# A change to a kernel

A Trainium2 kernel in raw Bass. Each change is traced through the code before it is run; then its result is given, and at the end why.

## The inputs

From the reference program:

~~~python
D_MODEL = 1024
BATCH = 1
SEQ = 512
DEPTH = 2
N_MEM = 256
BLOCK_Q = 128
MIX_WIDTH = D_MODEL
MEM_WIDTH = D_MODEL // 4
MAIN_WIDTH = MIX_WIDTH - MEM_WIDTH
MEM_HEADS = 4
MEM_DIM = MEM_WIDTH // MEM_HEADS
MLA_V = 64
MLA_HEADS = MAIN_WIDTH // MLA_V
MLA_NOPE = 64
MLA_ROPE = 32
MLA_QK = MLA_NOPE + MLA_ROPE
Q_LORA = 384
KV_LORA = 256
ROPE_THETA = 10000.0
MAX_POS_OFFSET = 4096
FOX_DIM = 64
FOX_HEADS = MAIN_WIDTH // FOX_DIM
EPS = 1e-6
N_A = (DEPTH + 1) // 2
N_B = DEPTH // 2
A_IN = Q_LORA + KV_LORA + MLA_ROPE + MEM_WIDTH + MIX_WIDTH
B_IN = 3 * MAIN_WIDTH + FOX_HEADS + MEM_WIDTH + MIX_WIDTH
DEPTH_2 = 1
CHUNK = 64
SSD_HEADS = 16
SSD_HEAD_DIM = 64
SSD_INNER = SSD_HEADS * SSD_HEAD_DIM
SSD_GROUPS = 2
SSD_STATE = 128
SSD_CONV = 4
SSD_SCAN_CHUNK = CHUNK
CONV_DIM = SSD_INNER + 2 * SSD_GROUPS * SSD_STATE
SB_HEADS = 16
SB_HEAD_DIM = 64
SB_INNER = SB_HEADS * SB_HEAD_DIM
SB_BLOCK = 128
N_BRANCH = 2
IN_COLS = sum(IN_SIZES)
_drawn_inputs = setup_inputs
def setup_inputs(seed=0):
    out = dict(first_inputs(seed))
    for name, value in second_inputs(seed + 1).items():
        if name != "x":
            out[name + "_2"] = value
    return out
def setup_inputs(seed=0):
    import zlib
    import numpy as np
    out = dict(_drawn_inputs(seed))
    spreads = {}
    factors = {'norm_post': 4.422,
     'mem_norm': 7.424,
     'q_norm_a': 6.038,
     'kv_norm_a': 3.917,
     'b_gate_2': 46.847,
     'conv_b_2': 17.932,
     'd_skip_2': 139.691,
     'norm_pre_2': 4.692,
     'dt_bias_2': 2.819,
     'a_log_2': 3.979,
     'ssd_norm_2': 23.935,
     'norm_post_2': 7.132}
    for name, (base, spread) in spreads.items():
        noise = np.random.default_rng([zlib.crc32(name.encode()), seed]).standard_normal(out[name].shape)
        drawn = base * np.exp(spread * noise) if base else spread * noise
        out[name] = __import__('jax').numpy.asarray(drawn.astype(out[name].dtype))
    for name, factor in factors.items():
        out[name] = (out[name] * factor).astype(out[name].dtype)
    return out
~~~

## The kernel

This version passes the check below. Parts that the changes do not touch are left out, as marked.

~~~python
from contextlib import ExitStack
import numpy as np
import concourse.bass as bass
from concourse import mybir
P = 128
F32 = mybir.dt.float32
I32 = mybir.dt.int32
BF16 = mybir.dt.bfloat16
F32R = mybir.dt.float32r
ALU = mybir.AluOpType
ACT = mybir.ActivationFunctionType
AX = mybir.AxisListType
ds = bass.ds
D = 1024
T = 512
MB = T // P
KD = D // P
N_MEM = 256
MEMB = N_MEM // P
MEM_W, MAIN_W = D // 4, D - D // 4
# ... lines 21 to 25 left out
Q_LORA, KV_LORA = 384, 256
# ... lines 27 to 39 left out
class Count:
    def __init__(self, sem):
        self.sem, self.total = sem, 0
    def take(self, n):
        mark = Mark(self.sem, self.total)
        self.total += n
        return mark
class Mark:
    def __init__(self, sem, base):
        self.sem, self.base = sem, base
    def __call__(self, n):
        return self.sem, n + self.base
class Projection:
    def __init__(self, n, groups, width, pieces, piece0, before, product, dst, func, loop, w, c0,
                 parity, banks_free, evac):
        self.shift = 0
        self.n = n
        self.groups = groups
        self.width = width
        self.pieces = pieces
        self.piece0 = piece0
        self.before = before
        self.turn = (2 if loop else n) * len(pieces)
        self.product = product
        self.dst = dst
        self.func = func
        self.loop = loop
        self.w = w
        self.c0 = c0
        self.parity = parity
        self.banks_free = banks_free
        self.evac = evac
    def done_after(self, k, q, g):
        return self.before + self.groups * q + g + 1 + self.groups * self.turn * k
    def done(self, k, s, g):
        return self.done_after(k, len(self.pieces) * (s + 1) - 1, g)
class Norm:
    def __init__(self, free, gain_in, high_act, src, blocks, norms, parts, gain, stat, sq, root, rinv, scaled, turned, normed):
        self.free = free
        self.gain_in = gain_in
        self.high_act = high_act
        self.src = src
        self.blocks = blocks
        self.norms = norms
        self.parts = parts
        self.gain = gain
        self.stat = stat
        self.sq = sq
        self.root = root
        self.rinv = rinv
        self.scaled = scaled
# ... lines 91 to 98 stand in the diff
        self.add = add
class Attend:
    def __init__(self, heads, width, keys, causal, scale, q, k, v, y0, extra_q, extra_k, staged, headT,
                 headT_out, scores, neg_max, exped, probT, probT_out, attended, weighed):
        self.heads = heads
        self.width = width
        self.keys = keys
        self.causal = causal
        self.scale = scale
        self.q = q
        self.k = k
        self.v = v
        self.y0 = y0
        self.extra_q = extra_q
        self.extra_k = extra_k
        self.staged = staged
        self.headT = headT
        self.headT_out = headT_out
        self.scores = scores
        self.neg_max = neg_max
        self.exped = exped
        self.probT = probT
        self.probT_out = probT_out
        self.attended = attended
        self.weighed = weighed
class Pair:
    def __init__(self, keys, causal, q, k, v, slot, less=None, ready=None, less_ready=None):
        self.keys = keys
        self.causal = causal
        self.q = q
        self.k = k
        self.v = v
        self.slot = slot
        self.less = less
        self.ready = ready
        self.less_ready = less_ready
class Sweep:
    def __init__(self, pairs, scored, lowest, exped, inverse, weights, turned, weights_in, valued, gated, high, low):
        self.pairs = pairs
        self.steps = [(p, b) for p, X in enumerate(pairs) for b in ((3, 0, 2, 1) if X.causal else (0, 1, 2, 3))]
        self.scored = scored
        self.lowest = lowest
        self.exped = exped
        self.inverse = inverse
        self.weights = weights
        self.turned = turned
        self.weights_in = weights_in
        self.valued = valued
        self.gated = gated
        self.high = high
        self.low = low
# ... lines 150 to 162 left out
def build(nc, i, out):
    ctx = ExitStack()
    with ctx:
# ... lines 166 to 169 left out
        bank = [ctx.enter_context(nc.psum_tensor(f"bank{n}", [P, 512], F32)) for n in range(8)]
        h = sb("h", [P, MB, D])
# ... lines 172 to 175 left out
        hn = sb("hn", [P, 2, D])
        junk = sb("junk", [P, D])
        row = sb("row", [P, D])
# ... lines 179 to 189 left out
        stat = sb("stat", [P, 40])
# ... lines 191 to 213 left out
        gate = cut(W0, MB, D)
        L0 = W0 + MB * D
# ... lines 216 to 225 left out
        mem_in = cut(L0 + 2560, MEMB, D)
# ... lines 227 to 236 left out
        f_sum = junk[0:B_H, 0:T]
# ... lines 238 to 243 left out
        c_xd = cut(0, MB - 1, D)
        c_x = cut(6144, MB, D)
        c_xdt = cut(10240, MB, D)
        c_y = cut(14336, MB, D)
        c_B = cut(18432, C_G, MB, C_N)
        c_sc = cut(19456, C_G, MB, P)
        prev = cut(20480, MB - 1, D)
# ... lines 251 to 257 left out
        s_v = cut(10240, MB, D)
# ... lines 259 to 262 left out
        G_PRE = [cut(at, D) for at in (0, 14336, 17920)]
        G_MEM, G_LAT, G_SSD = cut(1024, D), cut(2048, Q_LORA + KV_LORA), cut(24064, D)
# ... lines 265 to 271 left out
        row_in = count("row_in")
        gain_in = count("gain_in")
        gain_first = count("gain_first")
        w_in = [count(f"w_in{n}") for n in range(RAW)]
        w_high, w_rest = count("w_high"), count("w_rest")
        consts = count("consts")
# ... lines 278 to 284 stand in the diff
            "gated", "gated_hi", "gated_lo")}
        pieces = []
        products = [0]
        last_bank = [0, 0]
        def project(w, c0, width, n, groups, product, dst, func=ACT.Copy, loop=False, evac=True, first=0,
                    parity=None, early=0):
# ... lines 291 to 294 left out
            piece0, before = len(pieces), products[0]
# ... lines 296 to 300 left out
            banks_free = C["evac"].total - last_bank[1] if evac else C["evac"].total - early
            last_bank[:] = [(parity + n - 1) % 2, groups if evac else 0]
            return Projection(n=n, groups=groups, width=width, pieces=of_chunk, piece0=piece0, before=before,
                              product=product, dst=dst, func=func, loop=loop, w=w, c0=c0, parity=parity,
                              banks_free=banks_free, evac=C["evac"].take(n * groups) if evac else None)
# ... lines 306 to 317 left out
        def tokens_by(k0=0):
            def product(x, w, kk, g):
                return x[:, k0 + kk, g * P:(g + 1) * P], w
            return product
        def by_tokens(x, w, kk, g):
            return w[:, g * P:min((g + 1) * P, w.shape[1])], x[:, kk, :]
        def to_columns(dst, c0=0):
            def place(S, k, s, g):
                return dst[:, g, ds((2 * k + s) * S.width + c0, S.width)]
            return place
        def project_sp(sp, S):
            def emit(k, s):
                for j, (r0, r) in enumerate(S.pieces):
                    q = s * len(S.pieces) + j
                    p = S.piece0 + q
                    if p >= RAW or not isinstance(k, int) or k:
                        sp.wait_ge(w_rest.sem, p - RAW + 1 + S.turn * k)
                    src = S.w.rearrange("(k p) n -> p k n", p=P)[:, r0:r0 + r, ds(S.c0 + (2 * k + s) * S.width, S.width)]
                    sp.dma_start(w_raw[p % RAW][:, 0:r * S.width].rearrange("p (k n) -> p k n", k=r),
                                 src).then_inc(w_in[p % RAW].sem, 16)
            chunk_turns(sp, S, emit)
# ... lines 339 to 349 left out
        def split_ahead_act(act, S, k, q):
            size = piece_size(S, k, q + 2)
            if size:
                act.wait_ge(C["product"].sem, S.done_after(k, q, S.groups - 1))
                high_part(act, S.piece0 + q + 2, size, S.turn // RAW * 16 * k if S.loop else 0)
        def project_pool(pool, S, early=None):
# ... lines 356 to 365 left out
        def project_pe(pe, S, acts=None, ready=None, between=None):
            if S.banks_free > 0:
                pe.wait_ge(C["evac"].sem, S.banks_free)
            def emit(k, s):
                if S.evac and (s or not isinstance(k, int) or k):
                    pe.wait_ge(*S.evac(S.groups * (s - 1 + 2 * k)))
                for j, (r0, r) in enumerate(S.pieces):
# ... lines 373 to 375 left out
                    if ready and isinstance(k, int) and k == 0 and s == 0:
                        pe.wait_ge(*ready(sum(n for _, n in S.pieces[:j + 1])))
                    wh, wl = (w[p % 2][:, 0:r * S.width].rearrange("p (k n) -> p k n", k=r) for w in (w_hi, w_lo))
                    for g in range(S.groups):
# ... lines 380 to 387 left out
                        mm.then_inc(C["product"].sem, 1)
# ... lines 389 to 391 left out
        def project_act(act, S, take=None, early=None, between=None, freed=None):
            def emit(k, s):
                last = len(S.pieces) - 1
                for j in range(last):
                    split_ahead_act(act, S, k, s * len(S.pieces) + j)
                    if freed and s == S.n - 1:
                        freed(j)
                for g in range(S.groups if S.evac else 0):
                    act.wait_ge(C["product"].sem, S.done(k, s, g))
                    if take:
                        take(k, s, g)
                    else:
                        to = S.dst(S, k, s, g)
                        nc.scalar.activation(to, bank_of(S, s, g)[0:to.shape[0], 0:to.shape[1]],
                                             S.func).then_inc(S.evac.sem, 1)
                if early and s == S.n - 1:
                    early()
                split_ahead_act(act, S, k, s * len(S.pieces) + last)
                if between:
                    between(s)
                if freed and s == S.n - 1:
                    freed(last)
            chunk_turns(act, S, emit)
        norm_stages = []
        def norm_stage(src, blocks, norms, parts, gain, free=None, gain_in=None):
            nn, np_ = len(norms), len(parts)
            norm_stages.append(1)
            return Norm(free=free, gain_in=gain_in, high_act=C["high_act"].take(blocks * 2), src=src, blocks=blocks, norms=norms, parts=parts, gain=gain,
                         stat=norm_stat[:, len(norm_stages) % 3],
                         sq=C["sq"].take(blocks * nn), root=C["root"].take(blocks * nn),
                         rinv=C["rinv"].take(blocks * nn), scaled=C["scaled"].take(blocks * nn),
                         turned=C["turned"].take(blocks * np_), normed=C["normed"].take(blocks * np_))
        def wait_free(eng, N):
            if N.free:
                eng.wait_ge(C["product"].sem, N.free.done_after(0, N.free.n * len(N.free.pieces) - 1,
                                                                N.free.groups - 1))
        def round_act(act, N, m):
            if m == 0:
                wait_free(act, N)
            for p, (a, c0, n, k0, b0) in enumerate(N.parts):
# ... lines 432 to 438 left out
        def norm_act(act, N, ready=None, rounds=True):
            for m in range(N.blocks + rounds):
                norm_act_step(act, N, m, ready, rounds)
        def norm_act_step(act, N, m, ready=None, rounds=True):
            if m < N.blocks:
                if ready:
                    act.wait_ge(*ready(m))
                for a, (c0, width) in enumerate(N.norms):
                    n = m * len(N.norms) + a
                    if n:
                        act.wait_ge(*N.sq(n))
                    nc.scalar.activation(junk[:, 0:width], N.src[:, m, c0:c0 + width], ACT.Square,
                                         accum_out=N.stat[:, n:n + 1]).then_inc(N.sq.sem, 1)
                    act.wait_ge(*N.sq(n + 1))
                    nc.scalar.activation(N.stat[:, 8 + n:9 + n], N.stat[:, n:n + 1], ACT.Sqrt,
                                         bias=eps_t[:, :], scale=1.0 / width).then_inc(N.root.sem, 1)
            if rounds and m:
                round_act(act, N, m - 1)
        def norm_pe(pe, N, ready=None):
            for m in range(N.blocks):
                if ready:
                    pe.wait_ge(*ready(m))
                for p, (a, c0, n, _, b0) in enumerate(N.parts):
# ... lines 462 to 466 left out
                    for c in range(n):
                        mm = nc.tensor.transpose(bank[b0 + m][:, c * P:(c + 1) * P],
                                                 rows[:, c0 + c * P:c0 + (c + 1) * P], ident[:, :])
# ... lines 470 to 473 left out
        def norm_scale(dve, N, m):
            if m == 0:
                dve.wait_ge(*N.gain_in)
            for a, (c0, width) in enumerate(N.norms):
                n = m * len(N.norms) + a
                dve.wait_ge(*N.root(n + 1))
                nc.vector.reciprocal(N.stat[:, 16 + n:17 + n], N.stat[:, 8 + n:9 + n]).then_inc(N.rinv.sem, 1)
            if m >= 2:
                dve.wait_ge(*N.turned((m - 1) * len(N.parts)))
            for a, (c0, width) in enumerate(N.norms):
                n = m * len(N.norms) + a
                dve.wait_ge(*N.rinv(n + 1))
                nc.vector.scalar_tensor_tensor(hn[:, m % 2, c0:c0 + width], N.src[:, m, c0:c0 + width],
                                               N.stat[:, 16 + n:17 + n], N.gain[:, c0:c0 + width],
                                               ALU.mult, ALU.mult).then_inc(N.scaled.sem, 1)
        def norm_dve_step(dve, N, m):
            def collect(m):
                for p, (a, c0, n, k0, b0) in enumerate(N.parts):
# ... lines 492 to 496 left out
            if N.norms and m < N.blocks:
                norm_scale(dve, N, m)
            if m == 1:
                wait_free(dve, N)
            if m:
                collect(m - 1)
# ... lines 503 to 553 stand in the diff
            return Attend(heads=heads, width=width, keys=keys, causal=causal_, scale=scale, q=q, k=k,
                         v=v, y0=y0, extra_q=extra_q, extra_k=extra_k,
                         staged=C["staged"].take(2 * heads), headT=C["headT"].take(2 * heads),
                         headT_out=C["headT_out"].take(2 * heads), scores=C["scores"].take(s),
                         neg_max=C["neg_max"].take(s),
                         exped=C["exped"].take(s), probT=C["probT"].take(s),
                         probT_out=C["probT_out"].take(s), attended=C["attended"].take(s),
                         weighed=C["weighed"].take(s))
        def n_keys(A, b):
            return b + 1 if A.causal else A.keys
        def stage_head(pool, A, k, a):
# ... lines 565 to 568 left out
            for parts, buf, n in ((parts_q, q_in[a], MB), (parts_k, k_in[a], A.keys)):
                for c0, src in parts:
                    ins = nc.gpsimd.tensor_copy(buf[:, 0:n, c0:c0 + src.shape[2]], src)
# ... lines 572 to 673 left out
        def attend_dve(dve, A):
# ... lines 675 to 690 left out
            def weigh(k, j):
# ... lines 692 to 695 left out
                nc.vector.scalar_tensor_tensor(y, bank[7][:, 0:HD], stat[:, 16 + j % 8:17 + j % 8], y,
                                               ALU.mult, ALU.mult).then_inc(A.weighed.sem, 1)
# ... lines 698 to 714 left out
        def sweep_pe(pe, A, turn_in, counts):
# ... lines 716 to 758 left out
            for s in range(steps + 2):
                score(s)
                before, after = counts(s)
# ... lines 762 to 767 left out
        def sweep_act(act, A, between, after):
            steps = len(A.steps)
            def exp(i):
# ... lines 771 to 778 left out
                nc.scalar.activation(w2[i % 4][:, 0:n], src[:, 0:n], ACT.Exp, bias=stat[:, i % 8:i % 8 + 1],
                                     scale=-1.0 if X.less else 1.0,
                                     accum_out=stat[:, 8 + i % 8:9 + i % 8]).then_inc(A.exped.sem, 1)
# ... lines 782 to 798 left out
        def sweep_dve(dve, A, after):
            steps = len(A.steps)
            def lowest(i):
# ... lines 802 to 806 left out
                if X.less:
                    nc.vector.tensor_tensor_reduce(far[i % 2][:, 0:n], bank[2 + i % 4][:, 0:n], X.less(e)[:, 0:n],
                                                   -1.0, 3e38, ALU.add, ALU.min,
                                                   stat[:, i % 8:i % 8 + 1]).then_inc(A.lowest.sem, 1)
# ... lines 811 to 813 left out
            def share(i):
                n = A.item(i)[4] * P
                dve.wait_ge(*A.exped(i + 1))
                nc.vector.reciprocal(stat[:, 16 + i % 8:17 + i % 8],
                                     stat[:, 8 + i % 8:9 + i % 8]).then_inc(A.inverse.sem, 1)
                dve.wait_ge(*A.inverse(i + 1))
                nc.vector.tensor_scalar(w2[i % 4][:, 0:n], w2[i % 4][:, 0:n], stat[:, 16 + i % 8:17 + i % 8], None,
                                        ALU.mult).then_inc(A.weights.sem, 1)
            def weigh(p):
# ... lines 823 to 826 left out
                nc.vector.tensor_tensor(gateT[:, at, :], bank[1][:, :], gateT[:, at, :],
                                        ALU.mult).then_inc(A.gated.sem, 1)
# ... lines 829 to 847 left out
        def head_of(src, stride, c0=0, width=HD, at=0):
# ... lines 849 to 851 left out
        def rows_of(src, stride, c0=0):
# ... lines 853 to 866 left out
        pre = [norm_stage(h, MB, whole, whole_parts, G_PRE[0], gain_in=(params_first.sem, 16))]
# ... lines 868 to 879 left out
        latent = norm_stage(lat, MB, [(0, Q_LORA), (Q_LORA, KV_LORA)],
# ... lines 881 to 892 left out
        pA_out = project(i["w_out"][0], 0, 512, 2, MB, tb, None, evac=False)
        post = [post_stage()]
        pre.append(norm_stage(h, MB, whole, whole_parts, G_PRE[1], pA_out, (gain_in.sem, 16)))
# ... lines 896 to 904 left out
        def half(t, e):
# ... lines 906 to 915 left out
        def fox_sp(sp):
            S = pB_qk
            for q in range(S.n):
                p = S.piece0 + q
                sp.wait_ge(w_rest.sem, p - RAW + 1)
                c0 = q % 2 * MAIN_W + q // 2 * P
                sp.dma_start(w_raw[p % RAW][:, :].rearrange("p (k n) -> p k n", k=KD),
                             S.w.rearrange("(k p) n -> p k n", p=P)[:, :, c0:c0 + P]).then_inc(w_in[p % RAW].sem, 16)
                if q == 0:
                    sp.wait_ge(f_out.sem, 1)
                for a in range(2) if q % 2 else ():
                    a += q - 1
                    sp.dma_start(f_rows[:, a, :], f_sum[a:a + 1, :].unsqueeze(1).to_broadcast([1, P, T])).then_inc(f_in[q // 2].sem, 16)
        def fox_pe(pe):
            S = pB_qk
            done = [0]
            def turn_in(n):
                for _ in range(n):
# ... lines 934 to 943 left out
                    if x == 23:
                        mm.then_inc(C["product"].sem, 1)
# ... lines 946 to 953 left out
        def fox_act(act):
            S = pB_qk
            def collect(q):
                p = q // 2
                act.wait_ge(C["product"].sem, S.done_after(0, q, 0))
# ... lines 959 to 969 left out
            def after(s):
# ... lines 971 to 975 left out
                if s == 4 * (MP + B_H // 2 - 1):
                    act.wait_ge(C["product"].sem, S.done_after(0, S.n - 1, 0))
# ... lines 978 to 982 left out
        def fox_dve(dve):
            def after(s):
                if s == 4 * (MP + B_H // 2 - 1):
                    dve.wait_ge(C["product"].sem, pB_qk.done_after(0, pB_qk.n - 1, 0))
# ... lines 987 to 991 left out
        pB_out = project(i["w_out"][1], 0, 512, 2, MB, tb, None, evac=False, first=3)
        post.append(post_stage())
        pre.append(norm_stage(h, MB, whole, whole_parts, G_PRE[2], pB_out, (gain_in.sem, 32)))
# ... lines 995 to 1005 left out
        ssd_norm = norm_stage(c_y, MB, [(0, 512), (512, 512)], [(0, 0, 4, 0, 0), (1, 512, 4, 4, 1)], G_SSD, None,
# ... lines 1007 to 1014 left out
        pC_out = project(i["w_out_2"][0], 0, 512, 2, MB, tb, None, evac=False, early=2)
# ... lines 1016 to 1025 left out
        sem = {n: c.sem for n, c in misc.items()}
# ... lines 1027 to 1035 left out
        def ssd_act(act):
# ... lines 1037 to 1041 left out
            def take(k, s, g):
                n = s * S.groups + g
                if reached(k, n, 2):
                    act.wait_ge(sem["conv_acc"], n - 1 + 4 * k)
                nc.scalar.activation(x_in[n % 2][:, TAPS - 1:TAPS - 1 + T], bank_of(S, s, g)[:, :],
                                     ACT.Copy).then_inc(S.evac.sem, 1)
                if reached(k, n, 1):
                    silu(k, n - 1)
            act.wait_ge(*pre[2].normed(1))
# ... lines 1051 to 1079 left out
            for m in range(MB):
                norm_act_step(act, ssd_norm, m, lambda m: (sem["ssd_gated"], 2 * m + 2), rounds=False)
            project_act(act, pC_zs, between=lambda m: rows_in(act, m))
        def rows_in(act, m):
            for a in range(2):
                act.wait_ge(*ssd_norm.turned(2 * m + a + 1))
# ... lines 1086 to 1090 left out
        BESIDE = [3] * (2 * MB) + [4] * C_G + [5, 5] * (C_H + 1) + [6] * (4 * (MB - 1))
        BESIDE.append(4 * 4 * 24 - sum(BESIDE))
        LAST_SLOT = len(BESIDE)
        def ended(slot):
            before = sum(BESIDE[:slot])
            return range(before // 24, (before + BESIDE[slot]) // 24)
        def beside_pe(pe, slot):
            before = sum(BESIDE[:slot])
            for x in range(before, before + BESIDE[slot]):
# ... lines 1100 to 1110 left out
                if x % 6 == 5:
                    mm.then_inc(C["product"].sem, 1)
        def beside_act(act, slot):
            for q in ended(slot):
                c = q // 4
                if q % 4 == 3:
# ... lines 1117 to 1121 left out
                    for g in range(MB):
                        act.wait_ge(C["product"].sem, pC_z.done_after(0, q, g))
# ... lines 1124 to 1210 left out
        def turn_rows(pe, m):
            if m == 1:
                pe.wait_ge(*pC_z.evac(4 * MB))
            for a in range(2):
                pe.wait_ge(*ssd_norm.scaled(2 * m + a + 1))
# ... lines 1216 to 1220 left out
                mm.then_inc(ssd_norm.turned.sem, 1)
        def ssd_pool(pool):
            pool.wait_ge(sem["ssd_dt"], 2)
            done = 0
            for n in range(C_H):
                if n >= 2:
                    pool.wait_ge(sem["ssd_seg"], n - 1)
                nc.gpsimd.tensor_tensor(segD[n % 2], tri_le[:, :].unsqueeze(1).to_broadcast([P, MB, P]),
                                        dtA[:, :, n:n + 1].to_broadcast([P, MB, P]),
                                        ALU.mult).then_inc(sem["ssd_seg_in"], 1)
# ... lines 1231 to 1237 left out
        def ssd_dve(dve, link):
# ... lines 1239 to 1242 left out
            nc.vector.scalar_tensor_tensor(acs, c_u, -1.0, c_u, ALU.mult, ALU.min).then_inc(sem["ssd_dt"], 1)
            dve.wait_ge(sem["ssd_ready"], 3)
            link(nc.vector.scalar_tensor_tensor(c_dt, c_u, 0.0, acs, ALU.max, ALU.add))
            nc.vector.scalar_tensor_tensor(dtA, c_dt, -1.0, a_neg[:, :].unsqueeze(1).to_broadcast([P, MB, C_H]),
                                           ALU.mult, ALU.mult).then_inc(sem["ssd_dt"], 1)
            for b in range(2):
                link(nc.vector.memset(x_in[b][:, 0:TAPS - 1], 0.0))
            def emit(k, s):
                for g in range(S.groups):
# ... lines 1252 to 1256 left out
                    nc.vector.tensor_scalar(to, src[:, 0:T], taps[0], conv_b[:, ds(4 * k + n, 1)],
                                            ALU.mult, ALU.add).then_inc(sem["conv_in"], 1)
# ... lines 1259 to 1268 left out
            for g in range(C_G):
                dve.wait_ge(sem["ssd_sc"], g + 1)
                nc.vector.tensor_tensor(c_sc[:, g],
                                        bank[OB + 2 + g][:, :].rearrange("p (m l) -> p m l", m=MB),
                                        tri_le[:, :].unsqueeze(1).to_broadcast([P, MB, P]),
                                        ALU.mult).then_inc(sem["ssd_sc_out"], 1)
            dve.wait_ge(sem["ssd_sc_out"], C_G)
            for n in range(C_H + 1):
                if n < C_H:
                    dve.wait_ge(sem["ssd_exp"], n + 1)
                    nc.vector.tensor_tensor(att[n % 2], att[n % 2], c_sc[:, n // GH],
                                            ALU.mult).then_inc(sem["ssd_att"], 1)
                if n:
# ... lines 1282 to 1284 left out
                    nc.vector.scalar_tensor_tensor(
                        c_y[:, :, of], c_x[:, :, of], dskip_row[:, a:a + 1],
                        bank[OB + 2 + a % 2][:, 0:MB * HD].rearrange("p (m d) -> p m d", m=MB),
                        ALU.mult, ALU.add).then_inc(sem["ssd_y"], 1)
                if n % 4 == 3 and n // 4 < MB - 1:
# ... lines 1290 to 1293 left out
                    nc.vector.tensor_tensor(c_xd[:, m].rearrange(by, d=HD), c_xdt[:, m].rearrange(by, d=HD),
                                            eend[:, m].unsqueeze(2).to_broadcast([P, C_H, HD]),
                                            ALU.mult).then_inc(sem["ssd_ready"], 1)
            dve.wait_ge(sem["ssd_y"], C_H)
            half = "p (h d) -> p h d"
            def per_head(t, m, g):
                return t[:, m, g * GH:(g + 1) * GH].unsqueeze(2).to_broadcast([P, GH, HD])
            for n in range(2 * (MB - 1)):
                m, g = n // 2, n % 2
                c0 = slice(g * 512, (g + 1) * 512)
# ... lines 1304 to 1307 left out
                if m:
                    nc.vector.tensor_tensor(prev[:, m, c0], prev[:, m, c0], bank[OB + n % 4][:, :],
                                            ALU.add).then_inc(sem["ssd_prev"], 1)
                    dve.wait_ge(sem["ssd_prev"], n + 1)
                else:
                    nc.vector.tensor_copy(prev[:, m, c0], bank[OB + n % 4][:, :]).then_inc(sem["ssd_prev"], 1)
                    dve.wait_ge(sem["ssd_prev"], n + 1)
            for n in range(2 * (MB - 1)):
                m, g = n // 2 + 1, n % 2
                dve.wait_ge(sem["ssd_off"], n + 1)
                nc.vector.tensor_tensor(off.rearrange(half, d=HD), bank[OB + n % 4][:, :].rearrange(half, d=HD),
                                        per_head(eacs, m, g), ALU.mult).then_inc(sem["ssd_off_out"], 1)
                dve.wait_ge(sem["ssd_off_out"], 2 * n + 1)
                y = c_y[:, m, g * 512:(g + 1) * 512]
                nc.vector.tensor_tensor(y, y, off, ALU.add).then_inc(sem["ssd_off_out"], 1)
                dve.wait_ge(sem["ssd_off_out"], 2 * n + 2)
            for m in range(MB):
                dve.wait_ge(*pC_z.evac(MB + m + 1))
                nc.vector.tensor_tensor(c_y[:, m, 512:1024], c_y[:, m, 512:1024], z_right[:, m],
                                        ALU.mult).then_inc(sem["ssd_gated"], 1)
                dve.wait_ge(sem["z_silu"], m + 1)
                nc.vector.tensor_tensor(c_y[:, m, 0:512], c_y[:, m, 0:512], z_left[m],
                                        ALU.mult).then_inc(sem["ssd_gated"], 1)
# ... lines 1331 to 1333 left out
        STEPS = 4 * PAIRS
# ... lines 1335 to 1346 left out
        def stick_sp(sp):
            S = pC_qk
            for q in range(S.n):
                p = S.piece0 + q
                sp.wait_ge(w_rest.sem, p - RAW + 1)
                c0 = Q0 + q % 2 * D + q // 2 * P
                sp.dma_start(w_raw[p % RAW][:, :].rearrange("p (k n) -> p k n", k=KD),
                             S.w.rearrange("(k p) n -> p k n", p=P)[:, :, c0:c0 + P]).then_inc(w_in[p % RAW].sem, 16)
        def stick_pe(pe):
            S = pC_qk
            done = [0]
            def turn_in(n):
                for _ in range(n):
# ... lines 1360 to 1369 left out
                    if x == 23:
                        mm.then_inc(C["product"].sem, 1)
# ... lines 1372 to 1412 left out
            for s in range(STEPS + 1):
                score(s)
                before, after = ((8, 6), (8, 2), (10, 6), (8, 0))[s % 4]
                if s >= STEPS - 4:
                    before, after = ((6, 6), (6, 6), (6, 6), (6, 0), (6, 0))[s - STEPS + 4]
# ... lines 1418 to 1425 left out
        def stick_act(act):
            S = pC_qk
            def collect(q):
                p = q // 2
                if q >= S.n:
                    act.wait_ge(C["product"].sem, S.done_after(0, q, 0))
# ... lines 1432 to 1434 left out
                act.wait_ge(C["product"].sem, S.done_after(0, q, 0))
# ... lines 1436 to 1481 left out
        def stick_dve(dve):
            def weigh(p):
# ... lines 1484 to 1486 left out
                nc.vector.tensor_tensor(o_gate[:, p, :], bank[1][:, :], o_gate[:, p, :],
                                        ALU.mult).then_inc(sem["s_y"], 1)
# ... lines 1489 to 1492 left out
            for i in range(2 * STEPS):
# ... lines 1494 to 1496 left out
                nc.vector.tensor_tensor_scan(left[i % 2][:, T - n:T][:, ::-1], x, x, 1.0,
                                             ALU.mult, ALU.bypass).then_inc(sem["scan"], 1)
# ... lines 1499 to 1502 left out
                nc.vector.tensor_tensor(w_[i % 4][:, 0:n], win[i % 4][:, 0:n], left[i % 2][:, T - n + 1:T + 1],
                                        ALU.mult).then_inc(sem["w"], 1)
# ... lines 1505 to 1507 left out
        def high_rows(act, S, j, rows, ready, made):
            act.wait_ge(C["product"].sem, S.done_after(0, (S.n - 1) * len(S.pieces) + j, S.groups - 1))
# ... lines 1510 to 1523 left out
        def gates_act(act):
# ... lines 1525 to 1528 left out
            project_act(act, pC_gate, sigmoid, freed=lambda j: high_rows(act, pC_gate, j, o_row, "s_y", "y_hi"))
            project_act(act, pC_sb, no_evac, freed=lambda j: (
                act.wait_ge(sem["n_in"], 2 * MB), high_rows(act, pC_sb, j, n_row, "y_lo", "n_hi")))
            project_act(act, pC_ssd, no_evac, freed=lambda j: high_rows(act, pC_ssd, j, gate_row, "merged", "m_hi"))
        def gates_dve(dve):
# ... lines 1534 to 1536 left out
            for s in range(4):
                if s == 3:
                    low_rows(dve, 0, n_row, "n_hi", "n_lo")
                for g in range(2):
                    n = 8 + 2 * s + g
                    dve.wait_ge(C["product"].sem, pC_sb.done(0, s, g))
                    nc.vector.tensor_tensor(gate_row(n), bank_of(pC_sb, s, g)[:, :], gate_row(n),
                                            ALU.mult).then_inc(pC_sb.evac.sem, 1)
            low_rows(dve, 1, n_row, "n_hi", "n_lo")
            dve.wait_ge(sem["qk"], 2 * PAIRS + 2)
            for s in range(4):
                if s == 3:
                    low_rows(dve, 0, gate_row, "m_hi", "m_lo")
                for g in range(2):
                    n = 2 * s + g
                    dve.wait_ge(C["product"].sem, pC_ssd.done(0, s, g))
                    nc.vector.tensor_tensor(gate_row(n), bank_of(pC_ssd, s, g)[:, :], gate_row(n),
                                            ALU.mult).then_inc(pC_ssd.evac.sem, 1)
                    dve.wait_ge(*pC_ssd.evac(n + 1))
                    dve.wait_ge(*pC_sb.evac(n + 1))
                    nc.vector.tensor_tensor(gate_row(n), gate_row(n), gate_row(8 + n),
                                            ALU.add).then_inc(sem["merged"], 1)
# ... lines 1559 to 1561 left out
        def _(sp):
            for m in range(MB):
                sp.dma_start(h[:, m, :], i["x"][0, m * P:(m + 1) * P, :]).then_inc(loaded_x[m].sem, 16)
            project_sp(sp, pA_lat)
            sp.dma_start(mem_in, i["mem"][0].rearrange("(m p) d -> p m d", p=P)).then_inc(loaded_mem.sem, 16)
            for S in (pA_qm, pA_gate, *p_mem, pA_q, pA_kv, pA_out, pB_v, pB_f, pB_qm, pB_gate):
                project_sp(sp, S)
            fox_sp(sp)
            for S in (pB_out, pC_dt, pC_x, pC_z, pC_v, pC_zs):
                project_sp(sp, S)
            stick_sp(sp)
# ... lines 1573 to 1579 stand in the diff
        def _(pool):
            link = chain(pool, "pool_self")
            for t, v in ((ident, 0.0), (tri_le, 1.0), (tri_gt, 1.0), (ident_b, 0.0),
                         (later_keys, 0.0), (not_before, 0.0)):
                link(nc.gpsimd.memset(t[:, :], v))
            nc.gpsimd.memset(ones[:, :], 1.0)
            nc.gpsimd.memset(eps_t[:, :], EPS)
# ... lines 1587 to 1611 left out
            project_pool(pool, pA_kv, early_A)
            attend_pool(pool, attA, pA_kv.evac(3 * MB))
            pool.wait_ge(*p_mem[-1].evac(MEMB))
            pool.wait_ge(*pA_qm.evac(MB))
            pool.wait_ge(*attA.headT(2 * A_H))
            attend_pool(pool, attAm, staged=False)
            pool.dma_start(row[:, :], i["norm_post"][0:1, :].partition_broadcast(P)).then_inc(row_in.sem, 16)
# ... lines 1619 to 1639 stand in the diff
            nc.scalar.preload_act_table_set("sqrt_and_others")
            act.wait_ge(consts.sem, 1)
            for m in range(MB + 1):
                norm_act_step(act, pre[0], m, lambda m: (loaded_x[m].sem, 16))
                if m in (1, 2):
                    high_part(act, m - 1, pieces[m - 1][0] * pieces[m - 1][1])
            with nc.allow_non_contiguous_dma("a few parameters, once"):
# ... lines 1647 to 1658 left out
            project_act(act, pA_lat)
# ... lines 1660 to 1662 left out
            project_act(act, pA_qm)
            norm_act(act, pre_mem, lambda m: (loaded_mem.sem, 16), rounds=False)
            project_act(act, pA_gate)
            norm_act(act, latent, rounds=False)
            round_all_act(act, pre_mem)
            for S in p_mem:
                project_act(act, S)
            round_all_act(act, latent)
            project_act(act, pA_q)
            project_act(act, pA_kv, early=lambda: enter_act(act, attA))
            attend_act(act, attA, attAm)
# ... lines 1674 to 1681 stand in the diff
            nc.scalar.activation(f_log, f_log, ACT.Exp).then_inc(sem["gates_exp"], 1)
            act.wait_ge(sem["gates_exp"], 1)
            nc.scalar.activation(f_log, f_log, ACT.Ln, bias=one_t[0:B_H, :]).then_inc(sem["gates_log"], 1)
            project_act(act, pB_qm, lambda k, s, g: scaled_rows(pB_qm, s, g))
# ... lines 1686 to 1699 stand in the diff
            dve.wait_ge(consts.sem, 1)
            norm_dve(dve, pre[0])
            dve.wait_ge(params.sem, 16 * 5)
            link(nc.vector.tensor_copy(pos_f[:, :], pos_i[:, :]))
            link(nc.vector.tensor_tensor(trig[:, 0], pos_f[:, :].unsqueeze(2).to_broadcast([P, MB, HALF]),
                                         inv[:, :].unsqueeze(1).to_broadcast([P, MB, HALF]), ALU.mult))
            rounder = 1.5 * 2.0 ** 23
            for n in range(2):
                link(nc.vector.tensor_scalar(turns_n[:, n], trig[:, 0], float(1 / (2 * np.pi)), 0.25 * n, ALU.mult, ALU.add))
                link(nc.vector.tensor_scalar(turns_n[:, n], turns_n[:, n], rounder, None, ALU.add))
# ... lines 1710 to 1715 left out
                for c in (c1, c2, c3):
                    link(nc.vector.scalar_tensor_tensor(turned[:, n], turns_n[:, n], -c, src, ALU.mult, ALU.add))
                    src = turned[:, n]
                if n:
                    link(nc.vector.tensor_scalar(turned[:, n], turned[:, n], float(np.pi / 2), None, ALU.add))
# ... lines 1721 to 1726 left out
            def rotate(x1, x2, y1, y2, c, s, t):
                for n, (x, f) in enumerate(((x1, c), (x2, s), (x2, c), (x1, s))):
                    ins = nc.vector.tensor_tensor(t[n], x, f, ALU.mult)
                link(ins)
                nc.vector.tensor_tensor(y1, t[0], t[1], ALU.subtract)
                return nc.vector.tensor_tensor(y2, t[2], t[3], ALU.add)
# ... lines 1733 to 1737 left out
            norm_dve(dve, latent)
            dve.wait_ge(*pA_q.evac(3 * MB))
            for m in range(MB):
                v = a_q[:, m, :].rearrange("p (h c) -> p h c", c=QK_A)
                x1, x2 = v[:, :, NOPE:NOPE + HALF], v[:, :, NOPE + HALF:QK_A]
                b = [trig[:, n, m, :].unsqueeze(1).to_broadcast([P, A_H, HALF]) for n in (1, 0)]
                ins = rotate(x1, x2, x1, x2, b[0], b[1], [t[:, m * A_H:(m + 1) * A_H, :] for t in rot])
            ins.then_inc(sem["rope_done"], 1)
            attend_dve(dve, attA)
            attend_dve(dve, attAm)
            norm_dve(dve, ytA)
            post_dve(dve, post[0], (row_in.sem, 16), pre[1])
            dve.wait_ge(*pB_f.evac(1))
            link(nc.vector.tensor_scalar(f_pre, f_pre, bf_col, None, ALU.add))
            nc.vector.scalar_tensor_tensor(f_log, f_pre, -1.0, f_pre, ALU.mult, ALU.min).then_inc(sem["gates_in"], 1)
            link(nc.vector.tensor_scalar(f_pre, f_pre, -1.0, 0.0, ALU.mult, ALU.max))
            dve.wait_ge(sem["gates_log"], 1)
            link(nc.vector.tensor_tensor(f_log, f_pre, f_log, ALU.add))
            nc.vector.tensor_tensor_scan(f_sum, f_log, f_log, 0.0, ALU.add, ALU.bypass).then_inc(f_out.sem, 1)
            fox_dve(dve)
            post_dve(dve, post[1], (row_in.sem, 32), pre[2])
            ssd_dve(dve, link)
            stick_dve(dve)
            gates_dve(dve)
            post_dve(dve, post[2], (row_in.sem, 48))
        @block.tensor
        def _(pe):
            pe.wait_ge(consts.sem, 1)
            norm_pe(pe, pre[0])
            project_pe(pe, pA_lat, pre[0])
            project_pe(pe, pA_qm)
            project_pe(pe, pA_gate)
            pe.wait_ge(*pA_gate.evac(2 * MB))
            pe.wait_ge(loaded_conv.sem, 48)
# ... lines 1772 to 1777 left out
            norm_pe(pe, latent)
            project_pe(pe, pA_q, latent)
# ... lines 1780 to 1786 left out
            project_pe(pe, pA_out, ytA)
            norm_pe(pe, pre[1])
            project_pe(pe, pB_v, pre[1])
# ... lines 1790 to 1795 left out
            project_pe(pe, pB_out, ready=attB.low)
            norm_pe(pe, pre[2])
            pe.wait_ge(*pre[2].normed(2 * MB))
# ... lines 1799 to 1802 left out
            project_pe(pe, pC_out, ready=lambda n: (sem["m_lo"], n))
def kernel(**inputs):
# ... lines 1805 to 1812 left out
    out = nc.dram_tensor("out_0", (1, T, D), F32, kind="ExternalOutput").ap()
# ... lines 1814 to 1816 left out
~~~

## The check

Each version is built for the chip and then run in the instruction-level simulator with its race detector on. The run must end, and the outputs must be finite and agree with the reference within bounds. A version can fail by a data race, a semaphore race, a deadlock, NaN or inf, wrong values, a read of memory that it has not written, or a refusal by the build. The simulator fills memory that was never written with NaN and refuses most reads of bytes that still belong to an earlier tile. The race detector takes semaphore waits and drains, with what follows from them, as order. Queue order serves between TensorE's matmuls and transposes, except in the row-tile case below; on another engine it does not order a compute instruction's write after an earlier compute instruction's read, whatever the distance. It also counts as data races, when nothing orders them, two engines on one PSUM bank and 32-partition quadrant, reads included; two matmuls from different row tiles of one tiling mode into one bank and quadrant; and two Pool instructions in which different Q7 cores both read or both write the same 16 partitions, the cores being counted from each operand's start partition. A wait on an engine's compute instruction covers its earlier compute instructions. Most reads of SBUF or PSUM bytes last written under another tensor's name are refused, padding included.

## Change 1, to the kernel above

~~~diff
--- before.py
+++ after.py
@@ -91,8 +91,9 @@
         self.turned = turned
         self.normed = normed
 class PostNorm:
-    def __init__(self, sq, sum, root, out, add):
+    def __init__(self, sq, gain, sum, root, out, add):
         self.sq = sq
+        self.gain = gain
         self.sum = sum
         self.root = root
         self.out = out
@@ -278,7 +279,7 @@
         stored = count("stored")
         C = {n: count(n) for n in (
             "product", "evac", "sq", "root", "rinv", "scaled", "turned", "high_act", "normed",
-            "post_sq", "post_sum", "post_root", "post_out", "post_add",
+            "post_sq", "post_gain", "post_sum", "post_root", "post_out", "post_add",
             "staged", "headT", "headT_out", "scores", "neg_max", "exped", "probT",
             "probT_out", "attended", "weighed",
             "pair_scores", "lowest", "inverse", "weights", "weights_turned", "weights_in", "valued",
@@ -503,51 +504,56 @@
         whole = [(0, D)]
         whole_parts = [(0, 0, 4, 0, 0), (0, 512, 4, 4, 4)]
         def post_stage():
-            return PostNorm(sq=C["post_sq"].take(2 * MB), sum=C["post_sum"].take(MB),
-                         root=C["post_root"].take(MB), out=C["post_out"].take(3 * MB),
-                         add=C["post_add"].take(2 * MB))
-        AHEAD = 1
-        def post_act(act, O, S, before, N=None):
+            return PostNorm(sq=C["post_sq"].take(2 * MB), gain=C["post_gain"].take(2 * MB), sum=C["post_sum"].take(MB),
+                            root=C["post_root"].take(MB), out=C["post_out"].take(MB), add=C["post_add"].take(MB))
+        AHEAD = 2
+        def out_act(act, O, S, before, N=None):
+            def square(half, m):
+                n = MB * half + m
+                act.wait_ge(C["product"].sem, S.done(0, half, m))
+                if n >= 2:
+                    act.wait_ge(*O.sq(n - 1))
+                nc.scalar.activation(junk[:, 512 * (n % 2):512 * (n % 2) + 512], bank[4 * half + m][:, :], ACT.Square,
+                                     accum_out=stat[:, 24 + n:25 + n]).then_inc(O.sq.sem, 1)
+            for q in range(4):
+                split_ahead_act(act, S, 0, q)
             act.wait_ge(*before)
             for m in range(MB):
-                act.wait_ge(C["product"].sem, S.done(0, 1, m))
-                for half in range(2):
-                    n = 2 * m + half
-                    if n >= 2:
-                        act.wait_ge(*O.sq(n - 1))
-                    nc.scalar.activation(junk[:, 512 * half:512 * half + 512], bank[4 * half + m][:, :], ACT.Square,
-                                         accum_out=stat[:, 24 + n:25 + n]).then_inc(O.sq.sem, 1)
+                square(0, m)
+            for q in range(4, 7):
+                split_ahead_act(act, S, 0, q)
+            for m in range(MB):
+                square(1, m)
                 act.wait_ge(*O.sum(m + 1))
                 nc.scalar.activation(stat[:, 32 + m:33 + m], stat[:, 32 + m:33 + m], ACT.Sqrt,
                                      bias=eps_t[:, :], scale=1.0 / D).then_inc(O.root.sem, 1)
                 if N and m >= AHEAD:
-                    norm_act_step(act, N, m - AHEAD, lambda m: O.add(2 * m + 2))
+                    norm_act_step(act, N, m - AHEAD, lambda m: O.add(m + 1))
+            split_ahead_act(act, S, 0, 7)
             for m in range(MB - AHEAD, MB + 1) if N else ():
-                norm_act_step(act, N, m, lambda m: O.add(2 * m + 2))
+                norm_act_step(act, N, m, lambda m: O.add(m + 1))
         def post_dve(dve, O, row_ready, N=None):
             dve.wait_ge(*row_ready)
             for m in range(MB):
-                dve.wait_ge(*O.sq(2 * m + 2))
-                nc.vector.tensor_tensor(stat[:, 32 + m:33 + m], stat[:, 24 + 2 * m:25 + 2 * m],
-                                        stat[:, 25 + 2 * m:26 + 2 * m], ALU.add).then_inc(O.sum.sem, 1)
+                dve.wait_ge(*O.sq(m + 1))
+                nc.vector.tensor_tensor(gate[:, m, 0:512], bank[m][:, :], row[:, 0:512],
+                                        ALU.mult).then_inc(O.gain.sem, 1)
+            for m in range(MB):
+                dve.wait_ge(*O.sq(MB + m + 1))
+                nc.vector.tensor_tensor(stat[:, 32 + m:33 + m], stat[:, 24 + m:25 + m],
+                                        stat[:, 28 + m:29 + m], ALU.add).then_inc(O.sum.sem, 1)
+                nc.vector.tensor_tensor(gate[:, m, 512:D], bank[4 + m][:, :], row[:, 512:D],
+                                        ALU.mult).then_inc(O.gain.sem, 1)
                 dve.wait_ge(*O.root(m + 1))
                 nc.vector.reciprocal(stat[:, 36 + m:37 + m], stat[:, 32 + m:33 + m]).then_inc(O.out.sem, 1)
-                dve.wait_ge(*O.out(3 * m + 1))
-                for half in range(2):
-                    c0 = 512 * half
-                    nc.vector.scalar_tensor_tensor(
-                        gate[:, m, c0:c0 + 512], bank[4 * half + m][:, :], stat[:, 36 + m:37 + m],
-                        row[:, c0:c0 + 512], ALU.mult, ALU.mult).then_inc(O.out.sem, 1)
+                dve.wait_ge(*O.gain(MB + m + 1))
+                dve.wait_ge(*O.out(m + 1))
+                nc.vector.scalar_tensor_tensor(h[:, m, :], gate[:, m, :], stat[:, 36 + m:37 + m], h[:, m, :],
+                                               ALU.mult, ALU.add).then_inc(O.add.sem, 1)
                 if N and m >= AHEAD:
                     norm_dve_step(dve, N, m - AHEAD)
             for m in range(MB - AHEAD, MB + 1) if N else ():
                 norm_dve_step(dve, N, m)
-        def post_pool(pool, O):
-            for m in range(MB):
-                for half in range(2):
-                    pool.wait_ge(*O.out(3 * m + 2 + half))
-                    c0 = slice(512 * half, 512 * half + 512)
-                    nc.gpsimd.tensor_tensor(h[:, m, c0], h[:, m, c0], gate[:, m, c0], ALU.add).then_inc(O.add.sem, 1)
         LAG = 2
         def attend_stage(heads, width, keys, causal_, scale, q, k, v, extra_q, extra_k, y0):
             s = 4 * heads
@@ -1573,7 +1579,7 @@
             for S in (pC_g0, pC_gate, pC_sb, pC_ssd, pC_out):
                 project_sp(sp, S)
             for m in range(MB):
-                sp.wait_ge(*post[2].add(2 * m + 2))
+                sp.wait_ge(*post[2].add(m + 1))
                 sp.dma_start(out[0, m * P:(m + 1) * P, :], h[:, m, :]).then_inc(stored.sem, 16)
             sp.wait_ge(stored.sem, 16 * MB)
         @block.gpsimd
@@ -1619,21 +1625,20 @@
             pool.wait_ge(*attAm.headT(2 * MEM_H))
             pool.dma_start(G_PRE[1], i["norm_pre"][1:2, :].partition_broadcast(P)).then_inc(gain_in.sem, 16)
             project_pool(pool, pA_out)
-            post_pool(pool, post[0])
+            pool.wait_ge(*post[0].gain(2 * MB))
             pool.dma_start(row[:, :], i["norm_post"][1:2, :].partition_broadcast(P)).then_inc(row_in.sem, 16)
             for S in (pB_v, pB_f, pB_qm, pB_gate, pB_qk):
                 project_pool(pool, S)
             pool.wait_ge(*attB.lowest(8 * (MP + 1)))
             pool.dma_start(G_PRE[2], i["norm_pre_2"].partition_broadcast(P)).then_inc(gain_in.sem, 16)
             project_pool(pool, pB_out)
-            post_pool(pool, post[1])
+            pool.wait_ge(*post[1].gain(2 * MB))
             pool.dma_start(row[:, :], i["norm_post_2"].partition_broadcast(P)).then_inc(row_in.sem, 16)
             project_pool(pool, pC_dt)
             project_pool(pool, pC_x)
             ssd_pool(pool)
             for S in (pC_zs, pC_qk, pC_g0, pC_gate, pC_sb, pC_ssd, pC_out):
                 project_pool(pool, S)
-            post_pool(pool, post[2])
         @block.scalar
         def _(act):
             act.dma_start(G_PRE[0], i["norm_pre"][0:1, :].partition_broadcast(P)).then_inc(params_first.sem, 16)
@@ -1674,8 +1679,7 @@
             attend_act(act, attAm)
             round_all_act(act, ytA)
             nc.scalar.preload_act_table_set("sqrt_and_others")
-            project_act(act, pA_out)
-            post_act(act, post[0], pA_out, latent.sq(2 * MB), pre[1])
+            out_act(act, post[0], pA_out, latent.sq(2 * MB), pre[1])
             project_act(act, pB_v)
             project_act(act, pB_f)
             act.wait_ge(sem["gates_in"], 1)
@@ -1686,14 +1690,12 @@
             project_act(act, pB_gate)
             fox_act(act)
             nc.scalar.preload_act_table_set("sqrt_and_others")
-            project_act(act, pB_out)
-            post_act(act, post[1], pB_out, pre[1].sq(MB), pre[2])
+            out_act(act, post[1], pB_out, pre[1].sq(MB), pre[2])
             ssd_act(act)
             stick_act(act)
             gates_act(act)
             nc.scalar.preload_act_table_set("sqrt_and_others")
-            project_act(act, pC_out)
-            post_act(act, post[2], pC_out, ssd_norm.sq(2 * MB))
+            out_act(act, post[2], pC_out, ssd_norm.sq(2 * MB))
         @block.vector
         def _(dve):
             link = chain(dve, "dve_self")
~~~

### Trace

1. The diff, hunk by hunk.
- `PostNorm` gains a `gain` mark, and `C` gains the counter `post_gain`.
- `post_stage` takes `gain` 2·MB = 8, `out` MB = 4 (was 12) and `add` 4 (was 8). `AHEAD` goes from 1 to 2.
- `out_act` replaces `project_act` followed by `post_act`. It touches banks 0 to 7, `junk`, `stat[24:36]`, and the weight splits q = 0 to 7.
- `post_dve` now writes `gate` as bank times `row`, with no `rinv`. It then adds into `h` on VectorE.
- `post_pool` is removed. Pool waits for `gain(2 * MB)` before each reload of `row`.
- The store waits for `add(m + 1)`.

2. Are the constants 4 and 7 in `out_act` right? A raw buffer viewed with k=KD and n=P holds 1024 columns, so width 512 gives r = 2. That is 4 pieces per chunk and 8 over n = 2. `project_act` called `split_ahead_act` with q = s·4 + j in the order 0 to 7, and the new order is also 0–3, 4–6, 7. The piece definitions are left out, but this size is consistent with all eight calls.

3. Are the squares of half 0 early? `square(0, m)` waits for `S.done(0, 0, m)` = before + 4·3 + m + 1, the last piece of chunk 0 for group m. Chunk 1 then writes banks 4–7, as `bank[4 * half + m]` shows, while ScalarE reads banks 0–3. `square(1, m)` waits for before + 28 + m + 1. No bank is shared at either time.

4. VectorE reads bank m after `O.sq(m + 1)`. Squares n = 0..3 are half 0, so ScalarE has left bank m by then. Bank 4+m is read after `O.sq(MB + m + 1)`, that is count 5+m, square n = 4+m. PE next writes bank m in `norm_pe` for the following norm, after `scaled`. VectorE issues that scaling for block 0 at m = 2, after the gains on banks 0–3 and on 4, 5, 6. Block m's transposes use banks m and 4+m, so each gain precedes them, and the semaphore on the scaling covers earlier VectorE instructions.

5. `junk`: n alternates between halves. For n ≥ 2 the wait `O.sq(n - 1)` means square n−2, the same half, has finished. For n = 0 and 1, the earlier norm's writes are covered by `before`. What about norm squares, which write all of `junk`? `norm_act_step(N, 0)` follows `O.sum(3)`, issued after `sq(7)`, so n = 6 has ended. `square(1, 3)` then follows `N.sq(1)`, waited for before that norm's Sqrt. Norm step 1 follows `O.sum(4)`, after `sq(8)`. All three junctions are ordered.

6. `stat`: the accumulators are 24+n with n = 4·half + m. The sum reads 24+m and 28+m, which are the two halves of block m. Sqrt waits for `sum(m + 1)`, the reciprocal for `root(m + 1)`, and the final operation for `out(m + 1)`. With one `out` per block, `take(MB)` agrees.

7. The final operation, `h = gate * rinv + h`, waits for `gain(MB + m + 1)`. For m = 0 that is 5: the four left halves plus right half 0. For m = 3 it is 8. Both halves of `gate[:, m]` are written first. The arithmetic is the old product in another order, plus the old add. The gain operation has one PSUM input and one SBUF input; the final one has two SBUF inputs at partition 0 and a [P,1] scalar. The Trainium skill's PSUM page allows VectorE one tensor input from PSUM, so both are legal.

8. `gate` is now written while chunk 1 is still running. Could someone still read its old content? For `pA_out`, `ready` = `ytA` is demanded through `sum` = 2, 4, 6, 8 in chunk 0, so every staged row has been normed before `done(0, 0, 0)`. For `pB_out`, `attB.low` is demanded likewise; for `pC_out`, `m_lo` up to 8. Transposes and high or low copies of the sources therefore precede the first gain, through product, then `sq`, then VectorE. That also orders VectorE's write behind its own earlier reads. Does chunk 1's moving operand itself lie in `gate`? Its layout is left out. The old code wrote `gate` after `done(0, 1, m)`, so it does not exclude that; no printed line puts it there.

9. `h`: the previous norm's reads precede its `scaled` and the later products, so the write in place is ordered. The next norm's ScalarE square waits for `add(m + 1)`. VectorE's `norm_scale` waits for `N.root`, which follows that square. The store waits for `post[2].add(m + 1)`; one increment per block matches.

10. `row`: its last reader is gain 8, and the Pool DMA waits for `gain(2 * MB)`. VectorE waits for 16, 32 and 48 as before. The removed Pool waits on `out` guarded Pool's accesses to `gate` and `h`, which no longer exist, and the reloads of `row` behind them, for which `gain(2 * MB)` now stands. The next writers of `gate` come after products of the following norm, which need VectorE's final add.

11. Deadlock at `AHEAD` = 2? At m = 2 ScalarE gives root 3, waits for `add(1)` (already given at m = 0), and gives `N.root(1)`. VectorE gives add 3 and runs norm step 0 on that root. At m = 3 ScalarE waits for sum 4, which follows norm step 0, then add 2, then rounds block 0. That needs `turned` from PE, hence the end of the output projection and `scaled(1)`. PE's last piece, 7, was split at q = 5, before the half 1 squares. Split q = 7 concerns piece 9 of the next projection, which PE reaches only after the norm. If Pool stalls on piece 9, VectorE does not depend on it: `row_in` and `gain_in` for this stage were issued before `project_pool` of the output. No cycle closes.

12. Splits 4–6 wait for products of q = 4–6, and their pieces were split at q = 2–4. For `pC_out` the calls with q = 6, 7 have the same arguments as before, and `if size:` guards them.

13. Weighing: no fault is found in the printed lines. The riskiest access is the early write of `gate` during chunk 1; the line that closes it for the old contents is `pe.wait_ge(*ready(sum(...)))` in chunk 0. Residual risk is the hidden arena layout and hidden uses of the old mark counts. The forecast is a pass.

Verdict before the run: it passes the check (chance of passing: 84 in 100).

### Result

The version passed the check. It also gave the right result on a Trainium2 chip.

## Why change 1 passed

A near version failed with a data race:

~~~text
PsumBankConflict: PSUM bank conflict (core 0): Activation READ(bank0) and the earlier DVE READ(bank0) both use PSUM bank 0, partitions 0-31, and nothing orders them: the earlier instruction is DVE instruction #362 and engine Activation is only synchronized with DVE instructions through #361.
Prior Instruction I-4094 : DVE TensorTensor wait:S[product]>=129 out=[dt.float32@arena_set+6656:[[27136, 128], [1, 512]]] in=[dt.float32@bank0_set:[[512, 128], [1, 512]], dt.float32@row_set:[[1024, 128], [1, 512]]] op=AluOpType.mult  update:S[post_gain]++1
[cut]
~~~

From that version to this one (the hunks that bear on the fault; 10 others are left out):

~~~diff
--- before.py
+++ after.py
@@ -535,8 +533,8 @@
             for m in range(MB - AHEAD, MB + 1) if N else ():
                 norm_act_step(act, N, m, lambda m: O.add(m + 1))
-        def post_dve(dve, O, S, row_ready, N=None):
+        def post_dve(dve, O, row_ready, N=None):
             dve.wait_ge(*row_ready)
             for m in range(MB):
-                dve.wait_ge(C["product"].sem, S.done(0, 0, m))
+                dve.wait_ge(*O.sq(m + 1))
                 nc.vector.tensor_tensor(gate[:, m, 0:512], bank[m][:, :], row[:, 0:512],
                                         ALU.mult).then_inc(O.gain.sem, 1)
~~~

Both `post_dve` on VectorE and `square(0, m)` on ScalarE read left bank m. This version holds because VectorE first runs `dve.wait_ge(*O.sq(m + 1))`. Half-0 squares are n = 0 to 3, so count m+1 means square m has completed and ScalarE has left that bank. The right half has the same guard in `O.sq(MB + m + 1)`, which means square 4+m is done before `bank[4 + m]` is read.

The near version waited only for `S.done(0, 0, m)` on `product` before its left gain, the same event on which `square(0, m)` waits. Both readers were released together with nothing between them. Its message shows this: a DVE mult with `wait:S[product]>=129` reads `bank0_set` and updates `post_gain`, and an Activation READ of bank0 is synchronized with DVE only through #361, not #362. The printed part does not name the Activation instruction; it is likely `square(0, 0)`.

The deciding rule is that two engines may not read one PSUM bank and 32-partition quadrant unordered. It comes from the message and the check. The Trainium skill's PSUM page agrees, counting ScalarE-read with VectorE-read as a collision. The near version was not run on a chip as far as shown.

The trace in hindsight. The forecast was right. Step 4 decided it: "Squares n = 0..3 are half 0, so ScalarE has left bank m by then."

Step 8 is false in "`ready` = `ytA`": `project_pe(pe, S, acts=None, ready=None, between=None)` takes `ytA` third, as `acts`, so the printed `ready` test with 2, 4, 6, 8 does not run for `pA_out`. What `acts` waits for is left out. The counts do apply to `pB_out` and `pC_out`, which pass `ready=`. Step 13 repeats the slip where it names the `ready` wait as the line that closes the early `gate` write: for `pA_out` that line does not run. Step 11's "piece 9 of the next projection" is also loose: `S.piece0 + q + 2` counts from the output projection's own first piece, so with 8 pieces there, index 9 is the second piece after it.

Step 2's piece definitions, step 8's layout and step 11's `turned` wait rested on left-out lines. The pass settles, in the simulator, the doubt about chunk 1's operand against the early `gate` write, and the deadlock question.

To carry over. When PSUM evacuation moves to a second engine while another still reads the same bank, check that the second reader waits for the first reader's completion, not merely for the matmul that releases both.
